# Attention softmax normalisation, router shift row and scratch-buffer budget reworked, with the vector tile schedule retuned

A Trainium2 kernel in Tile, reviewed for correctness before it was run.

## The reference

~~~python
import jax, jax.numpy as jnp
from jax import lax
import numpy as np
D_MODEL = 2048
BATCH = 1
SEQ = 256
DEPTH = 1
CHUNK = 64
HEAD_DIM = 64
D_MIX = D_MODEL
N_HEADS_A = (D_MIX // 2) // HEAD_DIM
N_KV_A = N_HEADS_A // 4
WINDOW = 128
N_PREV_A = WINDOW // CHUNK
N_HEADS_B = (D_MIX // 2) // HEAD_DIM
N_PREV_B = 8
REL_CLIP = 128
N_REL = 2 * REL_CLIP + 1
DA_Q = N_HEADS_A * HEAD_DIM
DA_KV = N_KV_A * HEAD_DIM
DB = N_HEADS_B * HEAD_DIM
D_IN = DA_Q + 2 * DA_KV + 3 * DB
N_GROUPS = 4
EXPERTS_PER_GROUP = 8
N_EXPERTS = N_GROUPS * EXPERTS_PER_GROUP
TOP_K_INNER = 2
D_EXPERT = D_MODEL // 4
EPS = 1e-6
NEG_INF = -1e30
kernel_name = "hybrid_chunk_swa_relbias_hiermoe"
def rms_norm(x, g):
    xf = x.astype(jnp.float32)
    y = xf * lax.rsqrt(jnp.mean(xf * xf, axis=-1, keepdims=True) + EPS)
    return (y * g.astype(jnp.float32)).astype(x.dtype)
def modulate(h, shift, scale):
    return h * (1 + scale[:, None, :]) + shift[:, None, :]
def alibi_slopes(n_heads):
    return jnp.exp2(-8.0 * jnp.arange(1, n_heads + 1, dtype=jnp.float32) / n_heads)
def chunk_band_attention(q, k, v, n_prev, bias_fn, sinks):
    b, s, hq, dh = q.shape
    hkv = k.shape[2]
    rep = hq // hkv
    n_chunks = s // CHUNK
    band = (n_prev + 1) * CHUNK
    pad = n_prev * CHUNK
    kp = jnp.pad(k, ((0, 0), (pad, 0), (0, 0), (0, 0)))
    vp = jnp.pad(v, ((0, 0), (pad, 0), (0, 0), (0, 0)))
    qc = q.reshape(b, n_chunks, CHUNK, hkv, rep, dh).transpose(1, 0, 2, 3, 4, 5)
    scale = dh ** -0.5
    def one_chunk(args):
        q_i, ci = args
        kb = lax.dynamic_slice_in_dim(kp, ci * CHUNK, band, axis=1)
        vb = lax.dynamic_slice_in_dim(vp, ci * CHUNK, band, axis=1)
        logits = jnp.einsum('bqgrd,bkgd->bgrqk', q_i, kb).astype(jnp.float32) * scale
        q_pos = ci * CHUNK + jnp.arange(CHUNK)
        k_pos = (ci - n_prev) * CHUNK + jnp.arange(band)
        rel = q_pos[:, None] - k_pos[None, :]
        logits = logits + bias_fn(rel).reshape(hkv, rep, CHUNK, band)[None]
        logits = jnp.where((k_pos >= 0)[None, None, None, None, :], logits, NEG_INF)
        m = jnp.max(logits, axis=-1, keepdims=True)
        if sinks is not None:
            sink = sinks.astype(jnp.float32).reshape(1, hkv, rep, 1, 1)
            m = jnp.maximum(m, sink)
        p = jnp.exp(logits - m)
        denom = jnp.sum(p, axis=-1, keepdims=True)
        if sinks is not None:
            denom = denom + jnp.exp(sink - m)
        probs = (p / denom).astype(v.dtype)
        return jnp.einsum('bgrqk,bkgd->bqgrd', probs, vb)
    out = lax.map(one_chunk, (qc, jnp.arange(n_chunks)))
    return out.transpose(1, 0, 2, 3, 4, 5).reshape(b, s, hq * dh)
def hier_moe(h, w_rg, b_rg, w_re, b_re, w_gate, w_up, w_down):
    t = h.reshape(-1, D_MODEL)
    n_tok = t.shape[0]
    g_logits = (t @ w_rg + b_rg).astype(jnp.float32)
    g_prob = jax.nn.softmax(g_logits, axis=-1)
    g_idx = jnp.argmax(g_logits, axis=-1)
    p_g = jnp.take_along_axis(g_prob, g_idx[:, None], axis=-1)
    e_logits = (t @ w_re + b_re).astype(jnp.float32).reshape(n_tok, N_GROUPS, EXPERTS_PER_GROUP)
    sel = jnp.take_along_axis(e_logits, g_idx[:, None, None], axis=1)[:, 0]
    top_v, top_i = lax.top_k(sel, TOP_K_INNER)
    w_sel = jax.nn.softmax(top_v, axis=-1) * p_g
    ids = g_idx[:, None] * EXPERTS_PER_GROUP + top_i
    combine = jnp.sum(jax.nn.one_hot(ids, N_EXPERTS, dtype=jnp.float32) * w_sel[..., None], axis=1)
    y = jnp.zeros((n_tok, D_MODEL), jnp.float32)
    for e in range(N_EXPERTS):
        a = jax.nn.silu(t @ w_gate[e]) * (t @ w_up[e])
        y = y + combine[:, e:e + 1] * (a @ w_down[e]).astype(jnp.float32)
    return y.astype(h.dtype).reshape(h.shape)
def setup_inputs(seed: int = 0) -> dict:
    key = jax.random.key(seed)
    ks = jax.random.split(key, 24)
    f32 = jnp.float32
    L = DEPTH
    def nrm(k, shape, s):
        return jax.random.normal(k, shape, f32) * s
    return {
        "x": nrm(ks[0], (BATCH, SEQ, D_MODEL), 1.0),
        "c": nrm(ks[1], (BATCH, D_MODEL), 1.0),
        "w_ada": nrm(ks[2], (L, D_MODEL, 6 * D_MODEL), 0.5 * D_MODEL ** -0.5),
        "b_ada": nrm(ks[3], (L, 6 * D_MODEL), 0.02),
        "g_mix": 1.0 + nrm(ks[4], (L, D_MODEL), 0.02),
        "w_in": nrm(ks[5], (L, D_MODEL, D_IN), D_MODEL ** -0.5),
        "sinks_a": nrm(ks[6], (L, N_HEADS_A), 0.5),
        "rel_bias_b": nrm(ks[7], (L, N_HEADS_B, N_REL), 0.2),
        "g_out_a": 1.0 + nrm(ks[8], (L, DA_Q), 0.02),
        "g_out_b": 1.0 + nrm(ks[9], (L, DB), 0.02),
        "w_out": nrm(ks[10], (L, D_MIX, D_MODEL), D_MIX ** -0.5),
        "g_ffn": 1.0 + nrm(ks[11], (L, D_MODEL), 0.02),
        "w_router_group": nrm(ks[12], (L, D_MODEL, N_GROUPS), D_MODEL ** -0.5),
        "b_router_group": nrm(ks[13], (L, N_GROUPS), 0.01),
        "w_router_expert": nrm(ks[14], (L, D_MODEL, N_EXPERTS), D_MODEL ** -0.5),
        "b_router_expert": nrm(ks[15], (L, N_EXPERTS), 0.01),
        "w_gate": nrm(ks[16], (L, N_EXPERTS, D_MODEL, D_EXPERT), D_MODEL ** -0.5),
        "w_up": nrm(ks[17], (L, N_EXPERTS, D_MODEL, D_EXPERT), D_MODEL ** -0.5),
        "w_down": nrm(ks[18], (L, N_EXPERTS, D_EXPERT, D_MODEL), D_EXPERT ** -0.5),
        "w_ada_final": nrm(ks[19], (D_MODEL, 2 * D_MODEL), 0.5 * D_MODEL ** -0.5),
        "b_ada_final": nrm(ks[20], (2 * D_MODEL,), 0.02),
        "g_final": 1.0 + nrm(ks[21], (D_MODEL,), 0.02),
    }
def reference(x, c, w_ada, b_ada, g_mix, w_in, sinks_a, rel_bias_b, g_out_a, g_out_b, w_out,
              g_ffn, w_router_group, b_router_group, w_router_expert, b_router_expert,
              w_gate, w_up, w_down, w_ada_final, b_ada_final, g_final):
    b, s, _ = x.shape
    c_act = jax.nn.silu(c)
    slopes = alibi_slopes(N_HEADS_A)
    for l in range(DEPTH):
        mod = c_act @ w_ada[l] + b_ada[l]
        sh1, sc1, gt1, sh2, sc2, gt2 = jnp.split(mod, 6, axis=-1)
        h = modulate(rms_norm(x, g_mix[l]), sh1, sc1)
        proj = h @ w_in[l]
        qa, ka, va, qb, kb, vb = jnp.split(
            proj, np.cumsum([DA_Q, DA_KV, DA_KV, DB, DB]).tolist(), axis=-1)
        qa = qa.reshape(b, s, N_HEADS_A, HEAD_DIM)
        ka = ka.reshape(b, s, N_KV_A, HEAD_DIM)
        va = va.reshape(b, s, N_KV_A, HEAD_DIM)
        qb = qb.reshape(b, s, N_HEADS_B, HEAD_DIM)
        kb = kb.reshape(b, s, N_HEADS_B, HEAD_DIM)
        vb = vb.reshape(b, s, N_HEADS_B, HEAD_DIM)
        def alibi_bias(rel):
            return -slopes[:, None, None] * jnp.abs(rel).astype(jnp.float32)[None]
        rb = rel_bias_b[l]
        def rel_bias(rel):
            idx = jnp.clip(rel, -REL_CLIP, REL_CLIP) + REL_CLIP
            return rb[:, idx].astype(jnp.float32)
        o_a = chunk_band_attention(qa, ka, va, N_PREV_A, alibi_bias, sinks_a[l])
        o_b = chunk_band_attention(qb, kb, vb, N_PREV_B, rel_bias, None)
        o = jnp.concatenate([rms_norm(o_a, g_out_a[l]), rms_norm(o_b, g_out_b[l])], axis=-1)
        x = x + gt1[:, None, :] * (o @ w_out[l])
        h = modulate(rms_norm(x, g_ffn[l]), sh2, sc2)
        y = hier_moe(h, w_router_group[l], b_router_group[l], w_router_expert[l],
                     b_router_expert[l], w_gate[l], w_up[l], w_down[l])
        x = x + gt2[:, None, :] * y
    modf = c_act @ w_ada_final + b_ada_final
    shf, scf = jnp.split(modf, 2, axis=-1)
    return modulate(rms_norm(x, g_final), shf, scf)
_drawn_inputs = setup_inputs
def setup_inputs(seed=0):
    import zlib
    import numpy as np
    out = dict(_drawn_inputs(seed))
    spreads = {}
    factors = {'g_mix': 7.524,
     'sinks_a': 4.817,
     'rel_bias_b': 2.797,
     'g_out_a': 8.0,
     'g_out_b': 7.481,
     'g_ffn': 5.402,
     'b_router_group': 8.0,
     'b_router_expert': 8.0,
     'g_final': 8.025,
     'b_ada_final': 2.848}
    for name, (base, spread) in spreads.items():
        noise = np.random.default_rng([zlib.crc32(name.encode()), seed]).standard_normal(out[name].shape)
        drawn = base * np.exp(spread * noise) if base else spread * noise
        out[name] = __import__('jax').numpy.asarray(drawn.astype(out[name].dtype))
    for name, factor in factors.items():
        out[name] = (out[name] * factor).astype(out[name].dtype)
    return out
~~~

## The kernel before

This version passed the check below.

Parts that the change does not touch are left out, as marked.

~~~python
import math
from contextlib import ExitStack
import concourse.bass as bass
import concourse.tile as tile
from concourse import mybir
from concourse._compat import with_exitstack
from concourse.masks import make_identity
F32 = mybir.dt.float32
I32 = mybir.dt.int32
AF = mybir.ActivationFunctionType
ALU = mybir.AluOpType
AX = mybir.AxisListType
PSUM = bass.MemoryType.PSUM
D = 2048
SEQ = 256
EPS = 1e-6
NA = 16
NB = 16
HD = 64
D_IN = 4608
NG, EPG, NE = 4, 8, 32
FE = 512
REL = 257
UW = 384
SLOTS = 32
NEG = -1e30
RING = 6
VECTOR_TILES = [2, 3, 2, 3, 2, 3, 2, 3, 2, 3, 2, 3, 2, 2, 2, 2, 3, 2, 1, 0]
ROW_ADA, ROW_FIN, ROW_MIX, ROW_FFN, ROW_GFIN, ROW_OA, ROW_OB = 0, 24, 32, 36, 40, 44, 46
class Ring:
    def __init__(self, nc, pool, depth):
        self.nc, self.pool, self.depth = nc, pool, depth
        self.items, self.tiles, self.free = [], [], []
    def add(self, shape, source):
        self.items.append((shape, source))
        self.free.append(False)
        return len(self.items) - 1
    def pump(self):
        while len(self.tiles) < len(self.items):
            i = len(self.tiles)
            if i >= self.depth and not all(self.free[: i - self.depth + 1]):
                return
            shape, source = self.items[i]
            t = self.pool.tile([128, 4096], F32, tag="ring", name=f"ring{i}")[:, 0 : math.prod(shape)]
            if len(shape) == 2:
                v = t.rearrange("p (a b) -> p a b", a=shape[0])
            else:
                v = t.rearrange("p (a b c) -> p a b c", a=shape[0], b=shape[1])
            if isinstance(source, list):
                for n, part in enumerate(source):
                    self.nc.sync.dma_start(out=v[:, :, n, :], in_=part)
            else:
                self.nc.sync.dma_start(out=t.rearrange("p (a b) -> p a b", a=shape[0]), in_=source)
            self.tiles.append(v)
    def get(self, i):
        self.pump()
        return self.tiles[i]
    def release(self, i):
        self.free[i] = True
        self.pump()
@with_exitstack
def block_kernel(ctx: ExitStack, tc: tile.TileContext, a: dict):
    nc = tc.nc
    V, S, G, PE = nc.vector, nc.scalar, nc.gpsimd, nc.tensor
    ctx.enter_context(tc.manual_schedule())
    const = ctx.enter_context(tc.tile_pool(name="const", bufs=1))
    ringp = ctx.enter_context(tc.tile_pool(name="ringp", bufs=RING))
    keep = ctx.enter_context(tc.tile_pool(name="keep", bufs=1))
    small = ctx.enter_context(tc.tile_pool(name="small", bufs=2))
    ring = Ring(nc, ringp, RING)
# ... lines 71 to 85 left out
    order = []
    for (name, h, src), count in zip(pe_tiles, VECTOR_TILES):
        part = ring.add((8, 512), src)
        extra = [(vn, k, n, ring.add((n, width), vs)) for vn, k, n, width, vs in vec_tiles[:count]]
        del vec_tiles[:count]
        order.append((name, h, part, extra))
    assert not vec_tiles
    shf_tiles = [ring.add((4, 1024), rows(fin, 512 * i, 4, 1024, 1024)) for i in range(4)]
    moe_tiles = []
    for g in range(8):
        e0 = 4 * g
        gu = []
        for J in range(4):
            for w in ("w_gate", "w_up"):
                part = a[w][:, J * 512 : (J + 1) * 512, :].rearrange("e (p j) f -> p e (j f)", j=4)
                gu.append([ring.add((2, 4, 512), part[:, e0 + 2 * h : e0 + 2 * h + 2, :]) for h in range(2)])
        dn = []
        if g < 7:
            for fc in range(4):
                part = a["w_down"][:, fc * 128 : (fc + 1) * 128, :].rearrange("e p n -> p e n")
                dn.append([ring.add((2, 2048), part[:, e0 + 2 * h : e0 + 2 * h + 2, :]) for h in range(2)])
        else:
            wd = a["w_down"][e0 : e0 + 4].rearrange("e (f p) n -> p e f n", p=128)
# ... lines 109 to 115 left out
    big = keep.tile([128, 2, D], F32, name="big")
    crow = big[0:16, 0, 0:128]
    S.dma_start(out=crow, in_=a["c"].rearrange("o (k p) -> (o k) p", p=128))
    x1 = keep.tile([128, 2, D], F32, name="x1")
    nc.sync.dma_start(out=x1, in_=a["x"].rearrange("(t p) n -> p t n", p=128))
    ring.pump()
    pr = const.tile([128, 512], F32, name="pr")
# ... lines 123 to 128 left out
    U = a["scratch"]
    ident = const.tile([128, 128], F32, name="ident")
    make_identity(nc, ident)
    ones = const.tile([128, 128], F32, name="ones")
    G.memset(ones, 1.0)
    tri = const.tile([128, 128], F32, name="tri")
    G.iota(tri, pattern=[[1, 128]], base=0, channel_multiplier=-1, allow_small_or_imprecise_dtypes=True)
    V.tensor_scalar(tri, tri, 0.0, None, op0=ALU.is_gt)
    absm = const.tile([128, 256], F32, name="absm")
    G.iota(absm, pattern=[[-1, 256]], base=128, channel_multiplier=1, allow_small_or_imprecise_dtypes=True)
# ... lines 139 to 141 left out
    slot = const.tile([128, 128], F32, name="slot")
    G.iota(slot, pattern=[[1, 128]], base=-1000, channel_multiplier=0, allow_small_or_imprecise_dtypes=True)
    first = const.tile([128, 8], F32, name="first")
    G.iota(first, pattern=[[1, 8]], base=-100, channel_multiplier=0, allow_small_or_imprecise_dtypes=True)
    def pick(r, m):
        return ident[:, r : r + 1].to_broadcast([128, m])
    def rsqrt_mean(src, scale, n, name):
        v = small.tile([128, n], F32, tag=f"rv{n}", name=f"rv_{name}")
        V.tensor_scalar(v, src, scale, EPS, op0=ALU.mult, op1=ALU.add)
        l = small.tile([128, n], F32, tag=f"rl{n}", name=f"rl_{name}")
        S.activation(l, v, AF.Sqrt)
        r = keep.tile([128, n], F32, name=f"r_{name}")
# ... lines 154 to 159 left out
    posk = keep.tile([128, 2, NE], F32, name="posk")
    comb = keep.tile([128, 2, NE], F32, name="comb")
    gsc2 = keep.tile([128, 16], F32, name="gsc2")
    sh2c = keep.tile([128, 16], F32, name="sh2c")
    R = {n: keep.tile([128, 512], F32, name=f"R_{n}") for n in ("gt2", "scf", "shf")}
    cact = keep.tile([128, 16], F32, name="cact")
    rounds = keep.tile([1, NE], I32, name="rounds")
    busy = keep.tile([1, 8], I32, name="busy")
    most = keep.tile([1, 1], I32, name="most")
    with ExitStack() as sa:
        pa = sa.enter_context(tc.tile_pool(name="pa", bufs=1))
        pa2 = sa.enter_context(tc.tile_pool(name="pa2", bufs=2))
        ps = sa.enter_context(tc.tile_pool(name="ps", bufs=2, space=PSUM))
        def bank(tag, name, bufs=2):
            return ps.tile([128, 512], F32, tag=tag, name=name, bufs=bufs)
        pc = bank("m", "pc", 1)
        PE.transpose(pc[:, 0:16], crow, ident[0:16, 0:16])
        ce = pa.tile([128, 16], F32, name="ce")
        S.activation(ce, pc[:, 0:16], AF.Exp, scale=-1.0)
        V.tensor_scalar(ce, ce, 1.0, None, op0=ALU.add)
        V.reciprocal(ce, ce)
        V.tensor_tensor(cact, pc[:, 0:16], ce, op=ALU.mult)
        sinks = const.tile([128, NA], F32, name="sinks")
        S.dma_start(out=sinks, in_=a["sinks_a"].broadcast_to([128, NA]))
        wr = const.tile([128, 16, 36], F32, name="wr")
        br = const.tile([1, 36], F32, name="br")
        S.dma_start(out=br[:, 0:4], in_=a["b_router_group"])
        S.dma_start(out=br[:, 4:36], in_=a["b_router_expert"])
        oT = pa.tile([128, 16, SEQ], F32, name="oT")
        stage = oT[:, 0:4, :].rearrange("p k n -> p (k n)")
        for n0, n, w in ((0, 4, "w_router_group"), (4, 32, "w_router_expert")):
            part = stage[:, n0 * 16 : (n0 + n) * 16]
            S.dma_start(out=part.rearrange("p (J jn) -> p J jn", J=4), in_=a[w].rearrange("(J p j) n -> p J (j n)", p=128, j=4))
            G.tensor_copy(wr[:, :, n0 : n0 + n], part.rearrange("p (k n) -> p k n", k=16))
        rel = oT[0:NB, 4:6, :].rearrange("p k n -> p (k n)")
        S.dma_start(out=rel[:, 0:256], in_=a["rel_bias_b"][:, 1:REL])
        G.tensor_copy(rel[:, 256:UW], rel[:, 255:256].to_broadcast([NB, UW - 256]))
        G.dma_start(out=U, in_=rel[:, 0:UW])
        p0 = bank("t", "p0")
        p1 = bank("t", "p1")
        for q in range(4):
            PE.transpose(p0[:, q * 128 : (q + 1) * 128], pr[:, q * 128 : (q + 1) * 128], ident)
        for q in range(4):
            PE.transpose(p1[:, q * 128 : (q + 1) * 128], pr[:, q:512:4], ident)
        def columns(psum, row, n):
            return psum.rearrange("p (q r) -> p r q", q=4)[:, row : row + n, :]
        bmod = pa.tile([128, 2, 4, 4], F32, name="bmod")
        for s in range(2):
            V.tensor_scalar(bmod[:, s], columns(p0, ROW_ADA + 4 * s, 4), float(s), None, op0=ALU.add)
        gmix = pa.tile([128, 4, 4], F32, name="gmix")
        V.tensor_copy(gmix, columns(p0, ROW_MIX, 4))
        gout = pa.tile([128, 4, 4], F32, name="gout")
        V.tensor_copy(gout, columns(p0, ROW_OA, 4))
        gffn = pa.tile([128, 4, 4], F32, name="gffn")
        V.tensor_copy(gffn, columns(p1, ROW_FFN, 4))
        bsh2 = pa.tile([128, 4, 4], F32, name="bsh2")
        V.tensor_copy(bsh2, columns(p1, ROW_ADA + 12, 4))
        bsc2 = pa.tile([128, 4, 4], F32, name="bsc2")
        V.tensor_scalar(bsc2, columns(p1, ROW_ADA + 16, 4), 1.0, None, op0=ALU.add)
        goutc = gout.rearrange("p r q -> p (r q)")
        ss = pa.tile([128, 2], F32, name="ss")
# ... lines 221 to 223 left out
        hT = pa.tile([128, 16, SEQ], F32, name="hT")
        for t in range(2):
            V.tensor_scalar(big[:, t, :], x1[:, t, :], r1[:, t : t + 1], None, op0=ALU.mult)
        oT_flat = oT.rearrange("p k n -> p (k n)")
        def turn_x():
            for k2 in range(8):
                pt = bank(("w", "s")[k2 % 2], f"xt{k2}")
                for kk in range(2):
                    for t in range(2):
                        c = 2 * k2 + kk
                        PE.transpose(pt[:, kk * 256 + t * 128 : kk * 256 + (t + 1) * 128], big[:, t, c * 128 : (c + 1) * 128], ident)
                S.copy(hT[:, 2 * k2 : 2 * k2 + 2, :].rearrange("p k n -> p (k n)"), pt)
        bflat = big.rearrange("p t n -> p (t n)")
        qA = oT[:, 0:8, :]
# ... lines 238 to 241 left out
        for q, (gemv, parts) in enumerate(first_quarters):
            mods = bank("t", f"mods{q}")
            on_vector = gemv[:3] if q else []
            acc = pa2.tile([128, 1024], F32, tag="acc", name=f"acc_first{q}").rearrange("p (s n) -> p s n", s=2) if q else None
            for i, idx in enumerate(gemv):
                w = ring.get(idx)
                for k in range(4):
                    c = cact[:, 4 * i + k : 4 * i + k + 1]
                    if idx not in on_vector:
                        for s in range(2):
                            r = 64 * s + 32 * (k % 2)
                            PE.matmul(
                                mods[r : r + 32, :], lhsT=c.to_broadcast([128, 32]), rhs=w[:, k, s, :],
                                start=i == len(on_vector) and k < 2, stop=i == 3 and k > 1 and not (q and k == 2), skip_group_check=True,
                            )
                    elif i or k:
                        V.scalar_tensor_tensor(acc, w[:, k], c, acc, op0=ALU.mult, op1=ALU.add)
                    else:
                        V.tensor_scalar(acc, w[:, k], c, None, op0=ALU.mult)
                ring.release(idx)
                if q == 0 and i == 1:
# ... lines 263 to 265 left out
            if q:
                for s in range(2):
                    PE.matmul(mods[64 * s : 64 * s + 32, :], lhsT=ones[:, 0:32], rhs=acc[:, s], start=False, stop=True, skip_group_check=True)
            row = oT_flat[:, 2048 + (q % 2) * 512 : 2560 + (q % 2) * 512]
            S.copy(row, mods)
            pt = bank("t", f"mod{q}")
            for c in range(4):
                PE.transpose(pt[:, c * 128 : (c + 1) * 128], row[:, c * 128 : (c + 1) * 128], ident)
            cols = small.tile([128, 2, 4], F32, tag="mod", name=f"mod{q}")
            V.tensor_reduce(cols, pt.rearrange("p (c s h r) -> p s c h r", c=4, s=2, h=2)[:, :, :, :, 0], axis=AX.X, op=ALU.add)
            V.tensor_tensor(cols, cols, bmod[:, :, q, :], op=ALU.add)
            V.tensor_tensor(cols[:, 1, :], cols[:, 1, :], gmix[:, q, :], op=ALU.mult)
            for c in range(4):
                k = 4 * q + c
                if c % 2:
                    S.activation(hT[:, k, :], hT[:, k, :], AF.Identity, bias=cols[:, 0, c : c + 1], scale=cols[:, 1, c : c + 1])
                else:
                    V.tensor_scalar(hT[:, k, :], hT[:, k, :], cols[:, 1, c : c + 1], cols[:, 0, c : c + 1], op0=ALU.mult, op1=ALU.add)
# ... lines 284 to 301 left out
        for s in range(4):
            dst = qA[:, 2 * s : 2 * s + 2, :].rearrange("p c n -> p (c n)")
            if s % 2:
                S.activation(dst, early[s], AF.Identity, scale=0.125)
            else:
                V.tensor_scalar(dst, early[s], 0.125, None, op0=ALU.mult)
        V.tensor_copy(vA.rearrange("p t n -> p (t n)"), early_v)
        accs = {}
        hflat = hT.rearrange("p k n -> p (k n)")
        gt1bc = hflat[:, 0:D]
        crt = pa.tile([128, 36], F32, name="crt")
        def vec_step(name, k, n, idx, kk):
            w = ring.get(idx)
            c = n * k + kk
            if c == 0:
                accs[name] = pa2.tile([128, 1024], F32, tag="acc", name=f"acc_{name[0]}{name[1]}")[:, 0 : 4096 // n]
                V.tensor_scalar(accs[name], w[:, 0, :], cact[:, 0:1], None, op0=ALU.mult)
            else:
                V.scalar_tensor_tensor(accs[name], w[:, kk, :], cact[:, c : c + 1], accs[name], op0=ALU.mult, op1=ALU.add)
            if kk == n - 1:
                ring.release(idx)
                if c == 15:
                    later.append([3, lambda: vec_finish(name)])
        def vec_steps(most=99):
            while queue and most and not (queue[0][1] == 0 and queue[0][4] == 0 and len(accs) == 2):
                vec_step(*queue.pop(0))
                most -= 1
        def vec_finish(name):
            acc = accs.pop(name)
            name, lead = name
            pm = bank("m", f"pm_{name}{lead}", 1)
            n = acc.shape[1] // 512
            for J in range(n):
                q = 32 * (lead + J)
                PE.matmul(pm[q : q + 32, :], lhsT=ones[:, 0:32], rhs=acc[:, J * 512 : (J + 1) * 512], start=True, stop=name != "gt1")
                if name == "gt1":
                    PE.matmul(pm[q : q + 32, :], lhsT=pick(ROW_ADA + 8 + lead + J, 32), rhs=pr, start=False, stop=True)
            part = slice(32 * lead, 32 * (lead + n))
            r = R[{"sh2": "scf", "sc2": "shf"}.get(name, name)]
            S.copy(r[part, :], pm[part, :])
            if name in ("sh2", "sc2") and lead:
                later.append([1, lambda: perm_columns(name, r)])
        def perm_columns(name, r):
            pm = bank("m", f"pp_{name}", 1)
            for q in range(4):
                PE.transpose(pm[:, q * 128 : (q + 1) * 128], r[:, q:512:4], ident)
            cols = pm.rearrange("p (q r) -> p r q", q=4)[:, 0:128:32, :]
            if name == "sh2":
                V.tensor_tensor(sh2c.rearrange("p (r q) -> p r q", q=4), cols, bsh2, op=ALU.add)
                later.append([1, router_row])
            else:
                g = gsc2.rearrange("p (r q) -> p r q", q=4)
                V.tensor_tensor(g, cols, bsc2, op=ALU.add)
                V.tensor_tensor(g, g, gffn, op=ALU.mult)
        def spread(r, dst, J):
            pm = bank("m", "pm_bc", 1)
            PE.matmul(pm, lhsT=pick(32 * J, 128), rhs=r, start=True, stop=True)
            S.copy(dst[:, J * 512 : (J + 1) * 512], pm)
        def router_row():
            pm = bank("m", "pm_rr", 1)
            PE.matmul(pm[:, 0:36], lhsT=ones[0:1, 0:128], rhs=br, start=True, stop=False)
            for k in range(16):
                PE.matmul(pm[:, 0:36], lhsT=sh2c[:, k : k + 1].to_broadcast([128, 128]), rhs=wr[:, k, :], start=False, stop=k == 15)
            V.tensor_copy(crt, pm[:, 0:36])
        half = {
            "qB0": oT[:, 8:12, :], "kB1": oT[:, 12:16, :],
            "kB0": bflat[:, 1536:2560].rearrange("p (c n) -> p c n", c=4), "vB0": bflat[:, 2560:3584].rearrange("p (t n) -> p t n", t=2),
            "qB1": pa.tile([128, 4, SEQ], F32, name="qB1"), "vB1": pa.tile([128, 2, 512], F32, name="vB1"),
        }
        sq = {"A": pa.tile([128, SEQ], F32, name="sqA"), "B": pa.tile([128, SEQ], F32, name="sqB")}
        rO = {}
        live = {}
        bias_tiles = {}
        def bias_B(pair):
            bt = pa2.tile([128, 2, 256], F32, tag="biasB", name=f"biasB{pair}")
            src = bass.AP(tensor=U.tensor, offset=U.offset + 2 * pair * UW, ap=[[1, 128], [UW, 2], [1, 256]])
            S.dma_start(out=bt, in_=src)
            G.memset(bt[0:64, :, 0:64], NEG)
            bias_tiles[pair] = bt
        def scores(kind, h):
            if kind == "A":
                b, kv = 64 * (h % 2), h // 4
                q, k = qA[b : b + 64, h // 2, :], (kA if kv % 2 == h % 2 else kS)[b : b + 64, kv // 2, :]
                bias = pa2.tile([128, 256], F32, tag="biasA", name=f"biasA{h}")
                G.tensor_scalar(bias, absm, -(2.0 ** (-8.0 * (h + 1) / NA)), None, op0=ALU.mult)
            else:
                i = h % 8
                b = 64 * (i % 2)
                q, k = half[f"qB{h // 8}"][b : b + 64, i // 2, :], half[f"kB{h // 8}"][b : b + 64, i // 2, :]
                bias = bias_tiles[h // 2][:, h % 2, ::-1]
            sp = bank("s", f"sp{kind}{h}")
            PE.matmul(sp[:, 0:128], lhsT=q[:, 0:128], rhs=k[:, 0:128], start=True, stop=True)
            PE.matmul(sp[:, 128:384], lhsT=q[:, 128:256], rhs=k, start=True, stop=True)
            yield
            st = pa2.tile([128, 384], F32, tag="st", name=f"st{kind}{h}")
            m = small.tile([128, 2], F32, tag="mx", name=f"mx{kind}{h}")
            low = -3e38
            V.tensor_tensor_reduce(st[:, 0:128], sp[:, 0:128], bias[:, 128:256], 1.0, low, ALU.add, ALU.max, m[:, 0:1])
            V.tensor_tensor_reduce(st[:, 128:384], sp[:, 128:384], bias, 1.0, low, ALU.add, ALU.max, m[:, 1:2])
            if kind == "B" and h % 2 and h // 2 < 6:
                bias_B(h // 2 + 2)
            if kind == "A":
                V.tensor_scalar(m, m, sinks[:, h : h + 1], -1.0, op0=ALU.max, op1=ALU.mult)
            else:
                V.tensor_scalar(m, m, -1.0, None, op0=ALU.mult)
            yield
            den = small.tile([128, 2], F32, tag="den", name=f"den{kind}{h}")
            S.activation(st[:, 0:128], st[:, 0:128], AF.Exp, bias=m[:, 0:1], accum_out=den[:, 0:1])
            S.activation(st[:, 128:384], st[:, 128:384], AF.Exp, bias=m[:, 1:2], accum_out=den[:, 1:2])
            if kind == "A":
                es = small.tile([128, 2], F32, tag="es", name=f"es{h}")
                S.activation(es, m, AF.Exp, bias=sinks[:, h : h + 1])
            yield
            if kind == "A":
                V.tensor_tensor(den, den, es, op=ALU.add)
            V.reciprocal(den, den)
            G.tensor_scalar(st[:, 0:128], st[:, 0:128], den[:, 0:1], None, op0=ALU.mult)
            G.tensor_scalar(st[:, 128:384], st[:, 128:384], den[:, 1:2], None, op0=ALU.mult)
            live[kind, h] = st
        def turn(kind, h):
            st = live.pop((kind, h))
            tp = bank("t", f"tp{kind}{h}")
            for i in range(3):
                PE.transpose(tp[:, i * 128 : (i + 1) * 128], st[:, i * 128 : (i + 1) * 128], ident)
            pt = pa2.tile([128, 384], F32, tag="pt", name=f"pt{kind}{h}")
            S.copy(pt, tp[:, 0:384])
            live["T", kind, h] = pt
        def values(kind, h):
            pt = live.pop(("T", kind, h))
            c = h // 2
            b = 64 * (h % 2)
            if h % 2 == 0:
                live["o"] = bank("v", f"op{kind}{c}", 1)
            op = live["o"]
            if kind == "A":
                v, col = vA, (h // 4) * 64
            else:
                v, col = half[f"vB{h // 8}"], (h % 8) * 64
            PE.matmul(op[b : b + 64, 0:256], lhsT=v[:, 0, col : col + 64], rhs=pt[:, 0:256], start=True, stop=False, skip_group_check=True)
            PE.matmul(op[b : b + 64, 128:256], lhsT=v[:, 1, col : col + 64], rhs=pt[:, 256:384], start=False, stop=True, skip_group_check=True)
            if h % 2:
                cc = c + (8 if kind == "B" else 0)
                S.activation(oT[:, cc, :], op[:, 0:256], AF.Identity, scale=goutc[:, cc : cc + 1])
                s = sq[kind]
                if c == 0:
                    S.activation(s, op[:, 0:256], AF.Square)
                else:
                    s2 = pa2.tile([128, SEQ], F32, tag="sq", name=f"sq{kind}{c}", bufs=1)
                    S.activation(s2, op[:, 0:256], AF.Square)
                    G.tensor_tensor(s, s, s2, op=ALU.add)
                if h == 15:
                    later.append([1, lambda: norm_o(kind)])
        def norm_o(kind):
            pm = bank("m", f"pn{kind}", 1)
            for t in range(2):
                PE.matmul(pm[:, t : t + 1], lhsT=sq[kind][:, t * 128 : (t + 1) * 128], rhs=ones[:, 0:1], start=True, stop=True)
            rO[kind] = rsqrt_mean(pm[:, 0:2], 1.0 / 1024, 2, f"o{kind}")
        ready, line, later = [], [], []
        def weave(n=1):
            for item in list(later):
                item[0] -= 1
                if item[0] <= 0:
                    later.remove(item)
                    item[1]()
            if not n:
                return
# ... lines 468 to 474 left out
            while heads:
                heads = [x for x in heads if next(x, "end") is None]
                vec_steps(2)
            del line[3:]
        dest = {"qB0": (half["qB0"], 0.125), "qB1": (half["qB1"], 0.125), "kB0": (half["kB0"], 1.0), "kB1": (half["kB1"], 1.0)}
        open_banks = {}
        def in_step(name, h, idx):
# ... lines 482 to 485 left out
            for s in range(2):
# ... lines 487 to 499 left out
                if h == 1:
                    if name[0] == "v":
                        S.copy(half[name][:, s, :], b[s])
                    else:
                        dst, scale = dest[name]
                        S.activation(dst[:, 2 * s : 2 * s + 2, :].rearrange("p c n -> p (c n)"), b[s], AF.Identity, scale=scale)
                weave(2 * s)
                yield
        ss2 = pa.tile([128, 2, 4], F32, name="ss2")
# ... lines 509 to 536 left out
        def router_turns(n):
            for c in range(2):
                tp = bank("t", f"x1t{n}{c}")
                hh = hflat[:, D + 1024 + c * 512 : D + 1024 + (c + 1) * 512].rearrange("p (j n) -> p j n", j=2)
                for j in range(2):
                    for t in range(2):
                        f = n * 512
                        PE.transpose(tp[:, j * 256 + t * 128 : j * 256 + (t + 1) * 128], x1[:, t, f + 2 * c + j : f + 512 : 4], ident)
                for j in range(2):
                    kk = 4 * n + 2 * c + j
                    if j:
                        S.activation(hh[:, j, :], tp[:, j * 256 : (j + 1) * 256], AF.Identity, scale=gsc2[:, kk : kk + 1])
                    else:
                        V.tensor_scalar(hh[:, j, :], tp[:, j * 256 : (j + 1) * 256], gsc2[:, kk : kk + 1], None, op0=ALU.mult)
        def router_products(n):
            if n == 0:
                lg["p"] = bank("v", "lg", 1)
            for c in range(2):
                hh = hflat[:, D + 1024 + c * 512 : D + 1024 + (c + 1) * 512].rearrange("p (j n) -> p j n", j=2)
                for j in range(2):
                    kk = 4 * n + 2 * c + j
                    for t in range(2):
                        PE.matmul(
                            lg["p"][:, t * 64 : t * 64 + 36], lhsT=hh[:, j, t * 128 : (t + 1) * 128], rhs=wr[:, kk, :],
                            start=kk == 0 and t == 0, stop=kk == 15, skip_group_check=True,
                        )
# ... lines 563 to 583 left out
        def shift_step(i):
            w = ring.get(shf_tiles[i])
            for k in range(4):
                for J in (2, 3):
                    PE.matmul(
                        shift[32 * J : 32 * J + 32, :], lhsT=cact[:, 4 * i + k : 4 * i + k + 1].to_broadcast([128, 32]),
                        rhs=w[:, k, (J - 2) * 512 : (J - 1) * 512], start=i + k == 0, stop=i + k == 6, skip_group_check=True,
                    )
# ... lines 592 to 598 left out
        def tmp(shape, name):
            return keep.tile(shape, F32, name=name)
        sst = tmp([128, 2], "sst")
        V.tensor_reduce(sst, ss2, axis=AX.X, op=ALU.add)
        r2 = rsqrt_mean(sst, 1.0 / D, 2, "n2")
        spare_o = oT.rearrange("p k n -> p (k n)")
        L = tmp([128, 2, 36], "L")
# ... lines 606 to 608 left out
        def over(x, n):
            return x.unsqueeze(2).to_broadcast([128, 2, n])
        def one_hot_max(v, n, name):
            m, mask, low = tmp([128, 2], f"{name}m"), tmp([128, 2, n], f"{name}h"), tmp([128, 2], f"{name}l")
            fb = first[:, 0:n].unsqueeze(1).to_broadcast([128, 2, n])
            V.tensor_reduce(m, v, axis=AX.X, op=ALU.max)
            V.tensor_tensor(mask, v, over(m, n), op=ALU.is_equal)
            V.tensor_tensor(mask, mask, fb, op=ALU.mult)
            V.tensor_reduce(low, mask, axis=AX.X, op=ALU.min)
            V.tensor_tensor(mask, fb, over(low, n), op=ALU.is_equal)
            return m, mask
# ... lines 620 to 623 left out
        pg = tmp([128, 2], "pg")
        hg8 = hg.unsqueeze(3).to_broadcast([128, 2, 4, 8])
        e4, selm = (spare_o[:, 256 + 64 * i : 320 + 64 * i].rearrange("p (t g e) -> p t g e", t=2, g=4) for i in range(2))
        V.tensor_tensor(e4, el, hg8, op=ALU.mult)
        se = tmp([128, 2, 8], "se")
        V.tensor_reduce(se, e4.rearrange("p t g e -> p t e g"), axis=AX.X, op=ALU.add)
        v1, h1 = one_hot_max(se, 8, "a")
        V.scalar_tensor_tensor(se, h1, -3e38, se, op0=ALU.mult, op1=ALU.add)
        v2, h2 = one_hot_max(se, 8, "b")
        h12 = tmp([128, 2, 8], "h12")
        V.tensor_tensor(h12, h1, h2, op=ALU.add)
        V.tensor_tensor(selm, hg8, h12.unsqueeze(2).to_broadcast([128, 2, 4, 8]), op=ALU.mult)
        sel = selm.rearrange("p t g e -> p t (g e)")
        pp = bank("m", "pp", 1)
        PE.matmul(pp[:, 0:32], lhsT=tri, rhs=sel[:, 0, :], start=True, stop=True)
        PE.matmul(pp[:, 32:64], lhsT=ones, rhs=sel[:, 0, :], start=True, stop=False)
        PE.matmul(pp[:, 32:64], lhsT=tri, rhs=sel[:, 1, :], start=False, stop=True)
        for t in range(2):
            PE.matmul(pp[0:32, 64:96], lhsT=ones[:, 0:32], rhs=sel[:, t, :], start=t == 0, stop=t == 1)
        V.scalar_tensor_tensor(posk.rearrange("p t e -> p (t e)"), sel.rearrange("p t e -> p (t e)"), -1000.0, pp[:, 0:64], op0=ALU.mult, op1=ALU.add)
        cnt = tmp([1, 32], "cnt")
        V.tensor_copy(cnt, pp[0:1, 64:96])
        S.copy(R["shf"][64:128, :], shift[64:128, :])
    pb1 = ctx.enter_context(tc.tile_pool(name="pb1", bufs=1))
    pb = ctx.enter_context(tc.tile_pool(name="pb", bufs=2))
    psb = ctx.enter_context(tc.tile_pool(name="psb", bufs=1, space=PSUM))
    def mbank(tag, name, bufs):
        return psb.tile([128, 512], F32, tag=tag, name=name, bufs=bufs)
    def spread(r, row, dst, js=range(4)):
        for J in js:
            pm = mbank("m", "bc", 2)
            PE.matmul(pm, lhsT=pick(32 * J, 128), rhs=r, start=True, stop=False)
            PE.matmul(pm, lhsT=pick(row + J, 128), rhs=pr, start=False, stop=True)
            S.copy(dst[:, J * 512 : (J + 1) * 512], pm)
    def place(pk, name):
        pt = pb.tile([128, 2, 4, SLOTS], F32, tag="place", name=f"pl_{name}")
        V.tensor_tensor(
            pt, pk.unsqueeze(3).to_broadcast([128, 2, 4, SLOTS]), slot[:, 0:SLOTS].unsqueeze(1).unsqueeze(1).to_broadcast([128, 2, 4, SLOTS]), op=ALU.is_equal
        )
        pn = pb1.tile([128, 2, 128], F32, tag="placen", name=f"pn_{name}")
        for t in range(2):
            V.tensor_scalar(pn[:, t, :], pt[:, t].rearrange("p e c -> p (e c)"), r2[:, t : t + 1], None, op0=ALU.mult)
        return pt, pn
    def gather_part(xg, pn, q, name):
        pm = mbank("m", f"g{q}_{name}", 2)
# ... lines 669 to 675 left out
        for i in range(4):
            kk = 4 * q + i
            if i % 2:
                S.activation(xg[:, kk, :], pm[:, i * 128 : (i + 1) * 128], AF.Identity, bias=sh2c[:, kk : kk + 1], scale=gsc2[:, kk : kk + 1])
            else:
                V.tensor_scalar(
                    xg[:, kk, :], pm[:, i * 128 : (i + 1) * 128], gsc2[:, kk : kk + 1], sh2c[:, kk : kk + 1], op0=ALU.mult, op1=ALU.add
                )
    def gather(pn, name):
# ... lines 685 to 688 left out
    def new_xg(name):
        return pb.tile([128, 16, 128], F32, tag="xg", name=f"xg_{name}")
    def scatter_matrix(pt, cb, name):
        pw = pb1.tile([128, 2, 4, SLOTS], F32, tag="placew", name=f"pw_{name}")
        V.tensor_tensor(pw, pt, cb.unsqueeze(3).to_broadcast([128, 2, 4, SLOTS]), op=ALU.mult)
        return turned(pw.rearrange("p t e c -> p t (e c)"), name)
    def turned(pw, name, pool=pb):
        pm = mbank("m", f"sm_{name}", 2)
        for t in range(2):
            PE.transpose(pm[:, t * 128 : (t + 1) * 128], pw[:, t, :], ident)
        sm = pool.tile([128, SEQ], F32, tag="smat", name=f"smat_{name}")
        S.copy(sm, pm[:, 0:SEQ])
        return sm
    def gate_up(bankt, xg, w, J):
# ... lines 703 to 711 left out
    def silu(gp, name):
        act = pb1.tile([128, 512], F32, tag="act", name=f"act_{name}")
        S.activation(act, gp, AF.Exp, scale=-1.0)
        V.tensor_scalar(act, act, 1.0, None, op0=ALU.add)
        V.reciprocal(act, act)
        V.tensor_tensor(act, act, gp, op=ALU.mult)
        return act
    def combined(act, up, name):
        V.tensor_tensor(act, act, up, op=ALU.mult)
        pm = mbank("m", f"at_{name}", 2)
        aT = pb1.tile([128, 4, 128], F32, tag="actT", name=f"actT_{name}")
        for c in range(4):
            PE.transpose(pm[:, c * 128 : (c + 1) * 128], act[:, c * 128 : (c + 1) * 128], ident)
        S.copy(aT.rearrange("p c n -> p (c n)"), pm)
        return aT
# ... lines 727 to 733 left out
    def gated(yp, ch, name, pool=pb):
        ys = pool.tile([128, 2, 512], F32, tag="ys", name=f"ys_{name}{ch}")
# ... lines 736 to 738 left out
    def gate(ys, y, ch, n):
        c = ch * 1024 + n * 512
        V.tensor_tensor(ys[:, n, :], y, gt2bc[:, c : c + 512], op=ALU.mult)
    def scatter(sm, ys, ch, name, last=False, ns=(0, 1)):
        for n in ns:
            for t in range(2):
# ... lines 745 to 751 left out
    gt2bc = pb1.tile([128, D], F32, name="gt2bc")
    ss3 = pb1.tile([128, 2, 4], F32, name="ss3")
    pt, pn = place(posk[:, :, 0:4], "g0")
    more = tmp([1, NE], "more")
    V.tensor_scalar(more, cnt, SLOTS + 128.0, None, op0=ALU.is_gt)
    V.scalar_tensor_tensor(more, cnt, float(SLOTS), more, op0=ALU.is_gt, op1=ALU.add)
    V.tensor_copy(rounds, more)
    V.tensor_reduce(cnt[:, 0:8], more.rearrange("p (g e) -> p g e", e=4), axis=AX.X, op=ALU.max)
    V.tensor_copy(busy, cnt[:, 0:8])
    V.tensor_reduce(cnt[:, 8:9], cnt[:, 0:8], axis=AX.X, op=ALU.max)
    V.tensor_copy(most, cnt[:, 8:9])
    V.tensor_reduce(pg, eg, axis=AX.X, op=ALU.add)
# ... lines 764 to 775 left out
    def further_rounds():
        with tc.If(nc.values_load(most[0:1, 0:1], min_val=0, max_val=2) > 0):
            pke = pb1.tile([128, 2], F32, name="pke")
            cbe = pb1.tile([128, 2], F32, name="cbe")
            with tc.For_i(0, 8, 1) as g, tc.If(nc.values_load(busy[0:1, bass.ds(g, 1)], min_val=0, max_val=2) > 0), tc.For_i(g * 4, g * 4 + 4, 1) as e:
# ... lines 781 to 784 left out
                with tc.For_i(0, n_e, 1) as _:
                    V.tensor_scalar(pke, pke, -128.0, None, op0=ALU.add)
                    pnf = pb1.tile([128, 2, 128], F32, tag="placen", name="pn_f")
                    pwf = pb1.tile([128, 2, 128], F32, tag="placew", name="pw_f")
# ... lines 789 to 794 left out
                    for J in range(4):
                        for w, pbk in (("w_gate", gf), ("w_up", uf)):
                            part = pb.tile([128, 4, 512], F32, tag="spare", name="spare")
# ... lines 798 to 805 left out
                    for ch in range(2):
                        ypf = [mbank("y", f"yf{ch}{n}", 4) for n in range(2)]
                        for c2 in range(2):
                            part = pb.tile([128, 2, 1024], F32, tag="spare", name="spare")
# ... lines 810 to 818 left out
    root = pb1.tile([128, 1], F32, name="root")
# ... lines 820 to 832 left out
    for g in range(8):
# ... lines 834 to 887 left out
        else:
            S.activation(root, ident[:, 0:1], AF.Sqrt)
            rl = pb1.tile([128, 512], F32, tag="act", name="rl")
# ... lines 891 to 904 left out
            ys = pb.tile([128, 2, 512], F32, tag="ys", name="ys_g71")
# ... lines 906 to 914 left out
    sst3 = pb1.tile([128, 2], F32, name="sst3")
# ... lines 916 to 929 left out
def kernel(**inputs):
# ... lines 931 to 943 left out
    for n, v in host.items():
        a[n] = nc.dram_tensor(n, v.shape, mybir.dt.from_np(v.dtype), kind="ExternalInput").ap()
    a["scratch"] = nc.dram_tensor("scratch", (NB, UW), F32, kind="Internal").ap()
    a["out"] = nc.dram_tensor("out", (SEQ, D), F32, kind="ExternalOutput").ap()
# ... lines 948 to 952 left out
~~~

## The change

The change moves softmax normalisation off GpSimd. ScalarE builds a diagonal matrix of reciprocal denominators, and the probability transpose becomes a matmul against it, so scaling and turning happen together. The router's shift row is computed with two VectorE multiply-and-reduce passes and two ones-matmuls instead of sixteen broadcast matmuls. SBUF for the diagonals comes from sharing the square-sum tile between the two attention kinds and single-buffering the ALiBi bias, and the streamed vector tiles are redistributed over the steps.

~~~diff
--- before.py
+++ after.py
@@ -24,9 +24,9 @@
 UW = 384
 SLOTS = 32
 NEG = -1e30
 RING = 6
-VECTOR_TILES = [2, 3, 2, 3, 2, 3, 2, 3, 2, 3, 2, 3, 2, 2, 2, 2, 3, 2, 1, 0]
+VECTOR_TILES = [2, 2, 3, 2, 2, 3, 2, 2, 3, 2, 2, 3, 2, 2, 3, 2, 3, 3, 1, 0]
 ROW_ADA, ROW_FIN, ROW_MIX, ROW_FFN, ROW_GFIN, ROW_OA, ROW_OB = 0, 24, 32, 36, 40, 44, 46
 class Ring:
     def __init__(self, nc, pool, depth):
         self.nc, self.pool, self.depth = nc, pool, depth
@@ -359,17 +359,21 @@
             S.copy(dst[:, J * 512 : (J + 1) * 512], pm)
         def router_row():
             pm = bank("m", "pm_rr", 1)
             PE.matmul(pm[:, 0:36], lhsT=ones[0:1, 0:128], rhs=br, start=True, stop=False)
-            for k in range(16):
-                PE.matmul(pm[:, 0:36], lhsT=sh2c[:, k : k + 1].to_broadcast([128, 128]), rhs=wr[:, k, :], start=False, stop=k == 15)
+            for i in range(2):
+                part = pa2.tile([128, 384], F32, tag="pt", name=f"rr{i}")
+                each = part[:, 0:288].rearrange("p (k n) -> p k n", k=8)
+                V.tensor_tensor(each, wr[:, 8 * i : 8 * i + 8, :], sh2c[:, 8 * i : 8 * i + 8].unsqueeze(2).to_broadcast([128, 8, 36]), op=ALU.mult)
+                V.tensor_reduce(part[:, 288:324], each.rearrange("p k n -> p n k"), axis=AX.X, op=ALU.add)
+                PE.matmul(pm[:, 0:36], lhsT=ones, rhs=part[:, 288:324], start=False, stop=i == 1)
             V.tensor_copy(crt, pm[:, 0:36])
         half = {
             "qB0": oT[:, 8:12, :], "kB1": oT[:, 12:16, :],
             "kB0": bflat[:, 1536:2560].rearrange("p (c n) -> p c n", c=4), "vB0": bflat[:, 2560:3584].rearrange("p (t n) -> p t n", t=2),
             "qB1": pa.tile([128, 4, SEQ], F32, name="qB1"), "vB1": pa.tile([128, 2, 512], F32, name="vB1"),
         }
-        sq = {"A": pa.tile([128, SEQ], F32, name="sqA"), "B": pa.tile([128, SEQ], F32, name="sqB")}
+        sq = dict.fromkeys("AB", pa.tile([128, SEQ], F32, name="sqs"))
         rO = {}
         live = {}
         bias_tiles = {}
         def bias_B(pair):
@@ -381,9 +385,9 @@
         def scores(kind, h):
             if kind == "A":
                 b, kv = 64 * (h % 2), h // 4
                 q, k = qA[b : b + 64, h // 2, :], (kA if kv % 2 == h % 2 else kS)[b : b + 64, kv // 2, :]
-                bias = pa2.tile([128, 256], F32, tag="biasA", name=f"biasA{h}")
+                bias = pa2.tile([128, 256], F32, tag="biasA", name=f"biasA{h}", bufs=1)
                 G.tensor_scalar(bias, absm, -(2.0 ** (-8.0 * (h + 1) / NA)), None, op0=ALU.mult)
             else:
                 i = h % 8
                 b = 64 * (i % 2)
@@ -414,16 +418,17 @@
             yield
             if kind == "A":
                 V.tensor_tensor(den, den, es, op=ALU.add)
             V.reciprocal(den, den)
-            G.tensor_scalar(st[:, 0:128], st[:, 0:128], den[:, 0:1], None, op0=ALU.mult)
-            G.tensor_scalar(st[:, 128:384], st[:, 128:384], den[:, 1:2], None, op0=ALU.mult)
-            live[kind, h] = st
+            dg = pa2.tile([128, 2, 128], F32, tag="dg", name=f"dg{kind}{h}")
+            for i in range(2):
+                S.activation(dg[:, i, :], ident, AF.Identity, scale=den[:, i : i + 1])
+            live[kind, h] = st, dg
         def turn(kind, h):
-            st = live.pop((kind, h))
+            st, dg = live.pop((kind, h))
             tp = bank("t", f"tp{kind}{h}")
             for i in range(3):
-                PE.transpose(tp[:, i * 128 : (i + 1) * 128], st[:, i * 128 : (i + 1) * 128], ident)
+                PE.matmul(tp[:, i * 128 : (i + 1) * 128], lhsT=st[:, i * 128 : (i + 1) * 128], rhs=dg[:, min(i, 1), :], start=True, stop=True)
             pt = pa2.tile([128, 384], F32, tag="pt", name=f"pt{kind}{h}")
             S.copy(pt, tp[:, 0:384])
             live["T", kind, h] = pt
         def values(kind, h):
~~~

## The check

The check is the build for the chip, then a run in the instruction-level simulator with its race detector on. The run must end, and the outputs must be finite and agree with the reference within bounds. The ways it can end:

A. it passes
B. a data race: two accesses to the same memory (SBUF, PSUM or DRAM) that nothing orders, a PSUM bank conflict among them
C. a semaphore race: a wait that different increments can meet, or an increment or clear that is not ordered with a wait and can change what the wait sees
D. deadlock or hang: instructions wait on each other for ever, whether the build finds the cycle, the simulator stops, or the run times out
E. NaN or inf turns up in an output or on the way
F. wrong values: finite, but they differ from the reference by more than the check allows
G. a read of memory that was never written or still holds another tile's data, or an access out of bounds
H. the build refuses the kernel: no space, an operand or instruction that the hardware rules do not allow, or a check of the builder such as low-precision accumulation
I. the chip stops the program with an error

## The review, before the run

**Slots of tag `pt` (least trust).** `router_row` now allocates `pa2.tile([128, 384], F32, tag="pt", name=f"rr{i}")`. `pa2` has `bufs=2`, and `turn` uses the same tag.
- A head's `pt` is written in `turn`, parked in `live["T", kind, h]`, and read only by the PE matmuls in `values`.
- `in_step` calls `weave(2 * s)`, so it alternates between 0 and 2. The loop over `heads` together with `del line[3:]` indicates pairs moving through scores, turn and values in successive weaves. The lines that do this are left out.
- On that reading, two `pt` tiles are live at the end of every full weave, which is both slots.
- `router_row` runs from `later` at the top of `weave`, before that weave's `values`.
- VectorE's write of `rr0` then waits for a slot. The slot is freed by a `values` matmul. That matmul sits behind `PE.matmul(pm[:, 0:36], lhsT=ones, rhs=part[:, 288:324], ...)` in PE's order under `manual_schedule`, and this matmul waits for `rr0`. That is a cycle.

**When `router_row` runs.** If the vector order is gt1, sh2, sc2 and so on, sh2 ends at tile 16. The new counts accumulate as 2, 4, 7, 9, 11, 14, 16, so that is the seventh step. The `later` delays of 3+1+1 add about two and a half steps, which lands inside paired attention. The case escapes only if sh2 comes much later, or if `weave` then runs one head at a time and leaves a slot free.

**`biasA` with `bufs=1`.** Both heads of a pair issue `G.tensor_scalar(bias, absm, ...)` before the first `yield`. The reads come after it, in `tensor_tensor_reduce`.
- The second bias waits for the first head's reductions, which are emitted later.
- If each engine only keeps its own order, GpSimd stalls and VectorE proceeds, with no cycle.
- If slots must be free in trace order, this is a second deadlock. `Ring.pump`, which emits a load only after a release, shows the author being careful about exactly that.

**Shared `sq`.** `values("A", 15)` queues `norm_o("A")` with count 1. The next `weave` emits it before any later `values`, so PE reads A's sums before B's first `Square` overwrites them. This holds if heads go A first and in order; the shared `live["o"]` already requires pairs to stay in sequence.

**`dg` slots.** There are two slots. Each tile is written in the last stage of `scores` and read in the next weave's `turn`. One pair fits, with `turn` ahead of the next pair's writes.

**Turn arithmetic.** `lhsT=st` block and `rhs=dg` give out[k, q] = st[q, k] / den[q]. `min(i, 1)` picks den 0 for the first block and den 1 for the other two, as the old scaling did. Exponentials are finite, so the zero products are safe.

**PSUM flags.** The three `tp` matmuls each open and close in disjoint columns. The Trainium skill's page "PSUM — Partial Sum Buffer" says a first matmul clears status bits and not data, so earlier blocks survive. The `pm_rr` group opens once, on the bias row, and closes at `i == 1`.

**Router arithmetic.** 8·36 = 288 product columns plus 36 sums fill 324 of 384. The reduction runs over k, and the all-ones lhsT sums partitions into every output row, matching the old sixteen products. All of it is float32.

**Space.** `dg` adds 2 × 1 KiB per partition. The shared `sq` saves 1 KiB and the single `biasA` saves 1 KiB, so the total is unchanged.

**`VECTOR_TILES`.** Both lists have 20 entries and sum to 44, so `assert not vec_tiles` holds. At the 3, 3 tail, part 18 needs the item six back (v39) released. That tile belongs to step 16, so the ring depth holds.

**Races and uninitialised reads.** All new accesses go through tracked tiles. Columns 324 to 383 of `part` are never read.

Chances: A 37, B 2, C 1, D 51, E 1, F 3, G 2, H 3, I 0.

Forecast: D

## The result

The version deadlocked.

~~~text
DeadlockException: Deadlock detected!
Tile rr0_1662 (needed by I-1663, InstTensorTensor from kernel.py::366) is waiting for a slot of tag 'pt' of pool 'pa2' (bufs=2); all of that tag's slots are held by ptA14_1589, ptA15_1595.
Tile ring60_1691 (needed by I-1692, InstDMACopy from kernel.py::53) is waiting for a slot of tag 'ring' of pool 'ringp' (bufs=6); all of that tag's slots are held by ring54_1454, ring55_1502, ring56_1566, ring57_1568, ring58_1620, ring59_1641.
If the tiles on a line above must be live at the same time, raise bufs= for their tag or give some of them another tag.
  line 953, in kernel: with tile.TileContext(nc) as tc:
~~~

## The repair

A later version passed the same check. Against the failing version:

~~~diff
--- before.py
+++ after.py
@@ -355,23 +355,23 @@
                 V.tensor_tensor(g, g, gffn, op=ALU.mult)
         def spread(r, dst, J):
             pm = bank("m", "pm_bc", 1)
             PE.matmul(pm, lhsT=pick(32 * J, 128), rhs=r, start=True, stop=True)
             S.copy(dst[:, J * 512 : (J + 1) * 512], pm)
         def router_row():
             pm = bank("m", "pm_rr", 1)
             PE.matmul(pm[:, 0:36], lhsT=ones[0:1, 0:128], rhs=br, start=True, stop=False)
             for i in range(2):
-                part = pa2.tile([128, 384], F32, tag="pt", name=f"rr{i}")
+                part = R["scf"]
                 each = part[:, 0:288].rearrange("p (k n) -> p k n", k=8)
                 V.tensor_tensor(each, wr[:, 8 * i : 8 * i + 8, :], sh2c[:, 8 * i : 8 * i + 8].unsqueeze(2).to_broadcast([128, 8, 36]), op=ALU.mult)
-                V.tensor_reduce(part[:, 288:324], each.rearrange("p k n -> p n k"), axis=AX.X, op=ALU.add)
-                PE.matmul(pm[:, 0:36], lhsT=ones, rhs=part[:, 288:324], start=False, stop=i == 1)
+                V.tensor_reduce(part[:, 288 + 36 * i : 324 + 36 * i], each.rearrange("p k n -> p n k"), axis=AX.X, op=ALU.add)
+                PE.matmul(pm[:, 0:36], lhsT=ones, rhs=part[:, 288 + 36 * i : 324 + 36 * i], start=False, stop=i == 1)
             V.tensor_copy(crt, pm[:, 0:36])
         half = {
             "qB0": oT[:, 8:12, :], "kB1": oT[:, 12:16, :],
             "kB0": bflat[:, 1536:2560].rearrange("p (c n) -> p c n", c=4), "vB0": bflat[:, 2560:3584].rearrange("p (t n) -> p t n", t=2),
             "qB1": pa.tile([128, 4, SEQ], F32, name="qB1"), "vB1": pa.tile([128, 2, 512], F32, name="vB1"),
         }
         sq = dict.fromkeys("AB", pa.tile([128, SEQ], F32, name="sqs"))
         rO = {}
         live = {}
@@ -380,19 +380,19 @@
             bt = pa2.tile([128, 2, 256], F32, tag="biasB", name=f"biasB{pair}")
             src = bass.AP(tensor=U.tensor, offset=U.offset + 2 * pair * UW, ap=[[1, 128], [UW, 2], [1, 256]])
             S.dma_start(out=bt, in_=src)
             G.memset(bt[0:64, :, 0:64], NEG)
             bias_tiles[pair] = bt
         def scores(kind, h):
             if kind == "A":
                 b, kv = 64 * (h % 2), h // 4
                 q, k = qA[b : b + 64, h // 2, :], (kA if kv % 2 == h % 2 else kS)[b : b + 64, kv // 2, :]
-                bias = pa2.tile([128, 256], F32, tag="biasA", name=f"biasA{h}", bufs=1)
+                bias = pa2.tile([128, 256], F32, tag="biasA", name=f"biasA{h}")
                 G.tensor_scalar(bias, absm, -(2.0 ** (-8.0 * (h + 1) / NA)), None, op0=ALU.mult)
             else:
                 i = h % 8
                 b = 64 * (i % 2)
                 q, k = half[f"qB{h // 8}"][b : b + 64, i // 2, :], half[f"kB{h // 8}"][b : b + 64, i // 2, :]
                 bias = bias_tiles[h // 2][:, h % 2, ::-1]
             sp = bank("s", f"sp{kind}{h}")
             PE.matmul(sp[:, 0:128], lhsT=q[:, 0:128], rhs=k[:, 0:128], start=True, stop=True)
             PE.matmul(sp[:, 128:384], lhsT=q[:, 128:256], rhs=k, start=True, stop=True)
@@ -445,19 +445,19 @@
             PE.matmul(op[b : b + 64, 0:256], lhsT=v[:, 0, col : col + 64], rhs=pt[:, 0:256], start=True, stop=False, skip_group_check=True)
             PE.matmul(op[b : b + 64, 128:256], lhsT=v[:, 1, col : col + 64], rhs=pt[:, 256:384], start=False, stop=True, skip_group_check=True)
             if h % 2:
                 cc = c + (8 if kind == "B" else 0)
                 S.activation(oT[:, cc, :], op[:, 0:256], AF.Identity, scale=goutc[:, cc : cc + 1])
                 s = sq[kind]
                 if c == 0:
                     S.activation(s, op[:, 0:256], AF.Square)
                 else:
-                    s2 = pa2.tile([128, SEQ], F32, tag="sq", name=f"sq{kind}{c}", bufs=1)
+                    s2 = pa2.tile([128, 384], F32, tag="pt", name=f"sq{kind}{c}")[:, 0:SEQ]
                     S.activation(s2, op[:, 0:256], AF.Square)
                     G.tensor_tensor(s, s, s2, op=ALU.add)
                 if h == 15:
                     later.append([1, lambda: norm_o(kind)])
         def norm_o(kind):
             pm = bank("m", f"pn{kind}", 1)
             for t in range(2):
                 PE.matmul(pm[:, t : t + 1], lhsT=sq[kind][:, t * 128 : (t + 1) * 128], rhs=ones[:, 0:1], start=True, stop=True)
             rO[kind] = rsqrt_mean(pm[:, 0:2], 1.0 / 1024, 2, f"o{kind}")
~~~

## Which parts matter

Each of these was run through the same check:

- only the part of the repair at lines 364 to 368 (from `part = pa2.tile([128, 384], F32, tag="pt", name=f"rr{i}")`) of the failing version: passed the check
- only the part of the repair at lines 389 to 389 (from `bias = pa2.tile([128, 256], F32, tag="biasA", name=f"biasA{h}", bufs=1`) of the failing version: was refused by the build ("ValueError: Not enough space for pool "pa2" with 23 kb per partition, max_allocated=0 in MemoryType.SB. There was 22.0625 kb per partition left /   Pool allocated at kernel.py:171 /   line 954, in kernel: block_kernel(tc, a)")
- only the part of the repair at lines 454 to 454 (from `s2 = pa2.tile([128, SEQ], F32, tag="sq", name=f"sq{kind}{c}", bufs=1)`) of the failing version: deadlocked, as before

## Why

**The fault.** `router_row` takes its work tile with `part = pa2.tile([128, 384], F32, tag="pt", name=f"rr{i}")`. Tag `pt` of pool `pa2` has two slots. `turn` uses the same tag for transposed probabilities, which stay live until `values` reads them.

**Code order.**
1. `turn` for heads A14 and A15 writes `ptA14_1589` and `ptA15_1595`, parks them in `live["T", kind, h]`, and fills both slots.
2. `router_row`, called from `later` at the top of `weave`, opens the `pm_rr` group. It then reaches `V.tensor_tensor(each, ...)`, which is I-1663 at line 366 and the first write of `rr0_1662`.
3. The matmul that reads `rr0` follows.
4. The matmuls in `values` for heads 14 and 15, which would free the slots, come after that. The two holders still being live, and `weave` running `later` first, point to this order. The `weave` lines that call `values` are left out.

**The cycle.** I-1663 waits for a `pt` slot. The slot waits for the `values` matmuls on PE. Under `tc.manual_schedule()` those stand behind the `rr0` matmul on PE, and that matmul waits for I-1663. The old `router_row` took no `pa2` slot, so it could run between `turn` and `values`.

**The `ring60` line is a consequence.** `Ring.pump` emits the load of `ring60_1691` only after `release` of item 54. In code order, the last read of ring54 therefore precedes that load, and that read has not run. The most likely reason is that it sits on an engine already stuck. The router part of the repair, run alone, cleared the whole report without touching the ring.

**What removes it.** Only lines 364 to 368 matter: applied alone, they passed. `part = R["scf"]` uses a `keep` tile allocated once, so `router_row` asks for no slot of `pa2`; its PSUM bank `pm_rr` is taken as before. Up to then `R["scf"]` holds the sh2 rows. `perm_columns` has already turned those into `sh2c` before it queues `router_row`. This is a cure, because the third live `pt` tile no longer exists.

The separate sum columns, `288 + 36 * i`, keep the second reduction from overwriting what the first matmul reads. They end at 360 of 512. Whether the move to `R["scf"]` passes without them was not run. Tile orders accesses to one tile, so they look like a matter of overlap.

**What does not.** Putting `s2` on tag `pt` deadlocked as before when run alone.

Restoring the second `biasA` buffer alone was refused for space. The tags of `pa2` add up as acc 8, biasB 4, biasA 1, st 3, dg 2, pt 3 and sq 1, which is 22 KiB. The second `biasA` makes 23, against 22.0625 left. In the full repair, `s2` leaving its own tag pays for that buffer, so the two edits are a trade of space. The passing partial repair still has `bufs=1` on `biasA`, so single buffering there was no deadlock.

By the same arithmetic, `bufs=3` on `pt` would need 1.5 KiB more and would not fit (not run).

**Not settled.** The report does not print the readers of `ptA14` and `ptA15`, nor which engine holds ring54's last read. Whether the new `VECTOR_TILES` affects where `router_row` lands was not run. Tile 16 falls in the seventh step under both lists.

## On a chip

The build stopped, so no program reached a chip. A program carrying these same waits would hang: the Trainium skill's page "Debugging Trainium Hangs" lists an unsatisfiable set of dependencies or semaphore waits among the causes of a kernel hang. No run shown tried it.

## The review in hindsight

The review named the cause and the letter. The deciding step was to ask who else uses tag `pt` and how long those tiles live: "two `pt` tiles are live at the end of every full weave, which is both slots". It then placed `router_row` between the writes and the reads: "`router_row` runs from `later` at the top of `weave`, before that weave's `values`". The tool's holders, `ptA14` and `ptA15`, are such a pair.

Its timing estimate, that the call "lands inside paired attention", also held. Neither stated escape applied, since both slots were held when `rr0` asked for one.

The second suspicion, `biasA` with `bufs=1`, was left open as a possible further deadlock. The repair of the router lines alone keeps `bufs=1` and passed, so that suspicion was unfounded. The review had also given the reading that fits the pass: GpSimd stalls while VectorE proceeds, with no cycle.

The space tally, "the total is unchanged", agrees with the build's figures: one more KiB was refused.

## What to carry to other kernels

When new code borrows the tag of an existing tile, count the tiles of that tag still live at every point where the new code can be called, deferred callbacks included. If all slots are held, and under `tc.manual_schedule()` the reads that would free them come later in code order on an engine that must first consume the new tile, the build deadlocks. A tile allocated once whose contents have already been consumed avoids the slot wait. Before proposing more `bufs`, add up the pool: here one extra KiB was refused.
